# A change to a kernel

A Trainium2 kernel in Tile. Each change is traced through the code before it is run; then its result is given, and at the end why.

## The inputs

From the reference program:

~~~python
D_MODEL = 2048
BATCH = 1
SEQ = 256
DEPTH = 2
N_EVEN = (DEPTH + 1) // 2
N_ODD = DEPTH // 2
CONV_DIM = D_MODEL // 2
CONV_GROUPS = 16
CONV_WIDTH = 3
DIFF_HEADS = 8
DIFF_D = (D_MODEL // 2) // (2 * DIFF_HEADS)
DIFF_V = 2 * DIFF_D
DIFF_QK = DIFF_HEADS * 2 * DIFF_D
HYB_IN = 3 * CONV_DIM + 2 * DIFF_QK + DIFF_HEADS * DIFF_V
HYB_OUT = CONV_DIM + DIFF_HEADS * DIFF_V
FOX_HEADS = 16
FOX_D = D_MODEL // FOX_HEADS
FOX_IN = 3 * D_MODEL + FOX_HEADS
D_FF = 4 * D_MODEL
Q_BLOCK = 128
EPS = 1e-6
kernel_name = "hybrid_shortconv_diffattn_fox_sqrelu"
_drawn_inputs = setup_inputs
def setup_inputs(seed: int = 0) -> dict:
    key = jax.random.key(seed)
    ks = jax.random.split(key, 20)
    nrm = jax.random.normal
    f32 = jnp.float32
    D = D_MODEL
    return {
        "x": nrm(ks[0], (BATCH, SEQ, D), f32),
        "norm1_g": 1.0 + 0.02 * nrm(ks[1], (DEPTH, D), f32),
        "norm2_g": 1.0 + 0.02 * nrm(ks[2], (DEPTH, D), f32),
        "hyb_w_in": nrm(ks[3], (N_EVEN, D, HYB_IN), f32) * D ** -0.5,
        "hyb_conv_w": nrm(ks[4], (N_EVEN, CONV_WIDTH, CONV_DIM), f32) * CONV_WIDTH ** -0.5,
        "hyb_dq_g": 1.0 + 0.02 * nrm(ks[5], (N_EVEN, DIFF_D), f32),
        "hyb_dk_g": 1.0 + 0.02 * nrm(ks[6], (N_EVEN, DIFF_D), f32),
        "hyb_lq1": 0.1 * nrm(ks[7], (N_EVEN, DIFF_D), f32),
        "hyb_lk1": 0.1 * nrm(ks[8], (N_EVEN, DIFF_D), f32),
        "hyb_lq2": 0.1 * nrm(ks[9], (N_EVEN, DIFF_D), f32),
        "hyb_lk2": 0.1 * nrm(ks[10], (N_EVEN, DIFF_D), f32),
        "hyb_subln_g": 1.0 + 0.02 * nrm(ks[11], (N_EVEN, DIFF_V), f32),
        "hyb_w_out": nrm(ks[12], (N_EVEN, HYB_OUT, D), f32) * HYB_OUT ** -0.5,
        "fox_w_in": nrm(ks[13], (N_ODD, D, FOX_IN), f32) * D ** -0.5,
        "fox_b_f": 3.0 + 0.5 * nrm(ks[14], (N_ODD, FOX_HEADS), f32),
        "fox_q_g": 1.0 + 0.02 * nrm(ks[15], (N_ODD, FOX_D), f32),
        "fox_k_g": 1.0 + 0.02 * nrm(ks[16], (N_ODD, FOX_D), f32),
        "fox_w_out": nrm(ks[17], (N_ODD, D, D), f32) * D ** -0.5,
        "mlp_w1": nrm(ks[18], (DEPTH, D, D_FF), f32) * D ** -0.5,
        "mlp_w2": nrm(ks[19], (DEPTH, D_FF, D), f32) * D_FF ** -0.5,
    }
def setup_inputs(seed=0):
    import zlib
    import numpy as np
    out = dict(_drawn_inputs(seed))
    spreads = {}
    factors = {'norm2_g': 2.74,
     'hyb_dq_g': 5.763,
     'hyb_dk_g': 5.745,
     'hyb_lk1': 200.0,
     'hyb_lq2': 8.0,
     'hyb_lk2': 8.0,
     'hyb_subln_g': 5.418,
     'fox_q_g': 105.232,
     'fox_k_g': 105.605,
     'hyb_lq1': 64.0,
     'fox_b_f': 26.384}
    for name, (base, spread) in spreads.items():
        noise = np.random.default_rng([zlib.crc32(name.encode()), seed]).standard_normal(out[name].shape)
        drawn = base * np.exp(spread * noise) if base else spread * noise
        out[name] = __import__('jax').numpy.asarray(drawn.astype(out[name].dtype))
    for name, factor in factors.items():
        out[name] = (out[name] * factor).astype(out[name].dtype)
    return out
~~~

## The kernel

This version passes the check below.

~~~python
import math
from contextlib import ExitStack
import concourse.bass as bass
import concourse.tile as tile
from concourse import mybir
from concourse._compat import with_exitstack
F32 = mybir.dt.float32
F32R = mybir.dt.float32r
AF = mybir.ActivationFunctionType
ALU = mybir.AluOpType
AX = mybir.AxisListType
PSUM = bass.MemoryType.PSUM
DRAM = bass.MemoryType.DRAM
P = 128
D = 2048
KT = D // P
CW = 512
NCH = D // CW
EPS = 1e-6
NEG = -1e30
@with_exitstack
def trunk_kernel(
    ctx: ExitStack,
    tc: tile.TileContext,
    x, norm1_g, norm2_g, hyb_w_in, hyb_conv_w, hyb_dq_g, hyb_dk_g,
    hyb_lq1, hyb_lk1, hyb_lq2, hyb_lk2, hyb_subln_g, hyb_w_out,
    fox_w_in, fox_b_f, fox_q_g, fox_k_g, fox_w_out, mlp_w1, mlp_w2, eye,
    out,
):
    nc = tc.nc
    const = ctx.enter_context(tc.tile_pool(name="const", bufs=1))
    resid = ctx.enter_context(tc.tile_pool(name="resid", bufs=1))
    actp = ctx.enter_context(tc.tile_pool(name="actp", bufs=9))
    wraw = ctx.enter_context(tc.tile_pool(name="wraw", bufs=3))
    wspl = ctx.enter_context(tc.tile_pool(name="wspl", bufs=3))
    qkv = ctx.enter_context(tc.tile_pool(name="qkv", bufs=2))
    work = ctx.enter_context(tc.tile_pool(name="work", bufs=2))
    small = ctx.enter_context(tc.tile_pool(name="small", bufs=2))
    dram = ctx.enter_context(tc.tile_pool(name="dram", bufs=1, space=DRAM))
    accp = ctx.enter_context(tc.tile_pool(name="accp", bufs=4, space=PSUM))
    tpp = ctx.enter_context(tc.tile_pool(name="tpp", bufs=4, space=PSUM))
    xall = resid.tile([P, NCH, 2, CW], F32, name="xr")
    xr = [xall[:, n] for n in range(NCH)]
    xv = x[0].rearrange("(t p) d -> p t d", p=P)
    ident = const.tile([P, P], F32, name="ident")
    nc.scalar.dma_start(ident, eye)
    grow = work.tile([P, 2 * P], F32, name="y")[:32, :P]
    nc.sync.dma_start(grow, norm1_g.rearrange("l (k p) -> (l k) p", p=P))
    for t in range(2):
        nc.sync.dma_start(xr[0][:, t, :], xv[:, t, 0:CW])
    nc.scalar.preload_act_table_set("natural_log_exp_and_others")
    g1 = const.tile([P, 32], F32, name="g1")
    ps = tpp.tile([P, CW], F32, name="tp")
    nc.tensor.transpose(ps[:, :32], grow, ident[:32, :32])
    nc.scalar.copy(g1, ps[:, :32])
    NROW = 61
    sv = const.tile([P, NROW], F32, name="sv")
    def gcol(which, l, kt):
        c = l * KT + kt
        return g1[:, c:c + 1] if which == 0 else sv[:, c:c + 1]
    pending = []
    late = []
    def flush():
        while late:
            late.pop(0)()
    def step():
        while pending:
            try:
                next(pending[0])
                return True
            except StopIteration:
                pending.pop(0)
        return False
    def until(done):
        while not done():
            assert step()
    def rsqrt(out_t, ss, inv_n, n):
        v = small.tile([P, n], F32, name=f"rv{n}")
        nc.vector.tensor_scalar(v, ss, inv_n, EPS, ALU.mult, ALU.add)
        y = small.tile([P, n], F32, name=f"ry{n}")
        nc.scalar.activation(y, v, AF.Ln)
        nc.scalar.activation(y, y, AF.Exp, scale=-0.5)
        t = small.tile([P, n], F32, name=f"rt{n}")
        nc.vector.tensor_tensor(t, y, y, ALU.mult)
        nc.vector.scalar_tensor_tensor(t, t, -0.5, v, ALU.mult, ALU.mult)
        nc.vector.scalar_tensor_tensor(out_t, t, 1.5, y, ALU.add, ALU.mult)
    class ActT:
        def __init__(self, row):
            self.row = row
            self.left = 4
            self.both = actp.tile([P, 4, 2, 2 * P], F32R, name="act")
            self.hi = self.both[:, :, 0, :]
            self.lo = self.both[:, :, 1, :]
        def split(self, sel, src, scalar, n):
            hi, lo = self.hi[sel], self.lo[sel]
            if scalar is None:
                nc.scalar.copy(hi, src)
                nc.vector.tensor_tensor(lo, src, hi.bitcast(F32), ALU.subtract)
            else:
                nc.scalar.activation(hi, src, AF.Copy, scale=scalar)
                nc.vector.scalar_tensor_tensor(lo, src, scalar, hi.bitcast(F32), ALU.mult, ALU.subtract)
            self.left -= n
    def split_w(src, shape=(4, CW), parts=1):
        n = src.shape[1]
        wh = wspl.tile([P, *shape], F32R, name="wh")[:, :n]
        wl = wspl.tile([P, *shape], F32R, name="wl")[:, :n]
        for i in range(parts):
            s = slice(i * n // parts, (i + 1) * n // parts)
            nc.scalar.copy(wh[:, s], src[:, s])
            nc.vector.tensor_tensor(wl[:, s], src[:, s], wh[:, s].bitcast(F32), ALU.subtract)
        return wh, wl
    def gemm(acts, w, c0, first=False):
        acc = []
        total = 4 * len(acts)
        i = 0
        for ai, a in enumerate(acts):
            raw = wraw.tile([P, 4, CW], F32, name="raw")
            src = w[a.row:a.row + CW, c0:c0 + CW].rearrange("(k p) n -> p k n", p=P)
            if first and ai == 0:
                for h in range(2):
                    nc.sync.dma_start(raw[:, 2 * h:2 * h + 2, :], src[:, 2 * h:2 * h + 2, :])
            else:
                nc.sync.dma_start(raw, src)
            wh, wl = split_w(raw, parts=2 if first else 1)
            if i == 0:
                flush()
                acc += [accp.tile([P, CW], F32, name="acc") for _ in range(2)]
            until(lambda: a.left <= 0)
            for h in range(2):
                for t in range(2):
                    ts = slice(t * P, (t + 1) * P)
                    for k in (2 * h, 2 * h + 1):
                        st, sp = i + k == 0, i + k == total - 1
                        nc.tensor.matmul(acc[t], a.hi[:, k, ts], wh[:, k, :], start=st, stop=False)
                        nc.tensor.matmul(acc[t], a.hi[:, k, ts], wl[:, k, :], start=False, stop=False)
                        nc.tensor.matmul(acc[t], a.lo[:, k, ts], wh[:, k, :], start=False, stop=sp)
                step()
            i += 4
        return acc
    class Norm:
        def __init__(self, which, l):
            self.which, self.l = which, l
            self.ss = small.tile([P, 2, NCH], F32, name="nss", bufs=3)
            self.acts = [ActT(n * CW) for n in range(NCH)]
            self.rstd = None
        def chunk(self, n):
            a = self.acts[n]
            for j in range(4):
                ps = tpp.tile([P, CW], F32, name="tp")
                for t in range(2):
                    nc.tensor.transpose(ps[:, t * P:(t + 1) * P], xr[n][:, t, j * P:(j + 1) * P], ident)
                a.split((slice(None), j), ps[:, :2 * P], gcol(self.which, self.l, 4 * n + j), 1)
                if j == 1:
                    yield
            for t in range(2):
                junk = work.tile([P, CW], F32, name="junk")
                nc.scalar.activation(junk, xr[n][:, t, :], AF.Square, accum_out=self.ss[:, t, n:n + 1])
            if n == NCH - 1:
                s = small.tile([P, 2], F32, name="nsum")
                nc.vector.tensor_reduce(s, self.ss, AX.X, ALU.add)
                self.rstd = small.tile([P, 2], F32, name="rstd", bufs=3)
                rsqrt(self.rstd, s, 1.0 / D, 2)
            yield
        def finish(self):
            until(lambda: self.rstd is not None)
        def r(self, t):
            self.finish()
            return self.rstd[:, t:t + 1]
    qk_tile = []
    def proj(nm, w, c0, name, first=False):
        acc = gemm(nm.acts, w, c0, first)
        if name == "q":
            qk_tile.append(qkv.tile([P, 4, CW], F32, name="qk"))
        o = qkv.tile([P, 2, CW], F32, name="v") if name == "v" else \
            qk_tile[-1][:, (0 if name == "q" else 2):(2 if name == "q" else 4), :]
        for t in range(2):
            nc.scalar.activation(o[:, t, :], acc[t], AF.Copy, scale=nm.r(t))
        return o
    lam_init = 0.8 - 0.6 * math.exp(-0.3 * 0)
    gains = const.tile([P, 3], F32, name="gains")
    mask = const.tile([P, 3 * P], F32, name="mask")
    ones = const.tile([P, P], F32, name="ones")
    triu = const.tile([P, P], F32, name="triu")
    nlam = const.tile([P, 1], F32, name="nlam")
    bfb = const.tile([P, 16], F32, name="bfb")
    GP = 16 * 32 + 96
    gw = const.tile([P, KT, 16], F32, name="gw")
    gws = const.tile([P, GP], F32R, name="gws")
    def setup():
        rows = work.tile([P, 2 * P], F32, name="y")[:, :P]
        lv = work.tile([P, 12 * P], F32, name="ob", bufs=1)[:, :2 * P].rearrange("p (v d) -> p v d", v=4)
        nc.scalar.dma_start(rows[0:32], norm2_g.rearrange("l (k p) -> (l k) p", p=P))
        nc.scalar.dma_start(rows[32:56], hyb_conv_w[0].rearrange("w (k p) -> (w k) p", p=P))
        for c in range(0, P, 64):
            nc.scalar.dma_start(rows[56:57, c:c + 64], hyb_dq_g)
            nc.scalar.dma_start(rows[57:58, c:c + 64], hyb_dk_g)
        nc.scalar.dma_start(rows[58:59], hyb_subln_g)
        nc.scalar.dma_start(rows[59:60], fox_q_g)
        nc.scalar.dma_start(rows[60:61], fox_k_g)
        for i, v in enumerate((hyb_lq1, hyb_lk1, hyb_lq2, hyb_lk2)):
            nc.scalar.dma_start(lv[:, i, :], v.broadcast_to([P, 64]))
        nc.scalar.dma_start(bfb, fox_b_f.broadcast_to([P, 16]))
        nc.scalar.dma_start(gw, fox_w_in[0, :, 3 * D:3 * D + 16].rearrange("(k p) n -> p k n", p=P))
        nc.gpsimd.memset(mask, 0.0)
        for b in (0, 2):
            nc.gpsimd.affine_select(
                out=mask[:, b * P:(b + 1) * P], in_=mask[:, b * P:(b + 1) * P], pattern=[[-1, P]],
                compare_op=ALU.is_ge, fill=NEG, base=0, channel_multiplier=1)
        nc.gpsimd.memset(ones, 1.0)
        nc.gpsimd.affine_select(
            out=triu, in_=ones, pattern=[[1, P]], compare_op=ALU.is_ge, fill=0.0, base=0,
            channel_multiplier=-1)
        yield
        yield
        ps = tpp.tile([P, CW], F32, name="tp")
        nc.tensor.transpose(ps[:, :NROW], rows[:NROW, :], ident[:NROW, :NROW])
        nc.vector.tensor_copy(sv, ps[:, :NROW])
        nc.vector.scalar_tensor_tensor(gains[:, 0:1], sv[:, 56:57], 64.0 ** -0.5, sv[:, 57:58], ALU.mult, ALU.mult)
        nc.vector.scalar_tensor_tensor(gains[:, 1:2], sv[:, 59:60], 128.0 ** -0.5, sv[:, 60:61], ALU.mult, ALU.mult)
        nc.vector.tensor_scalar(gains[:, 2:3], sv[:, 58:59], 1.0 - lam_init, None, ALU.mult)
        yield
        lp = work.tile([P, 2, P], F32, name="y")[:, :, :64]
        nc.vector.tensor_tensor(lp, lv[:, 0::2, :], lv[:, 1::2, :], ALU.mult)
        ls = small.tile([P, 2], F32, name="ls", bufs=1)
        nc.vector.tensor_reduce(ls, lp, AX.X, ALU.add)
        nc.scalar.activation(ls, ls, AF.Exp)
        nc.vector.tensor_tensor(nlam, ls[:, 1:2], ls[:, 0:1], ALU.subtract)
        nc.vector.tensor_scalar(nlam, nlam, -lam_init, None, ALU.add)
        yield
    def head_norm(tiles, hd):
        g = CW // hd
        m = len(tiles) * 2 * g
        ss = small.tile([P, m], F32, name=f"hss{m}")
        for i, q in enumerate(tiles):
            for t in range(2):
                sq = work.tile([P, CW], F32, name="junk")
                nc.scalar.activation(sq, q[:, t, :], AF.Square)
                nc.vector.tensor_reduce(
                    ss[:, (2 * i + t) * g:(2 * i + t + 1) * g],
                    sq.rearrange("p (h d) -> p h d", d=hd), AX.X, ALU.add)
            yield
        rs = small.tile([P, m], F32, name=f"hrs{m}")
        rsqrt(rs, ss, 1.0 / hd, m)
        for i, q in enumerate(tiles):
            for t in range(2):
                v = q[:, t, :].rearrange("p (h d) -> p h d", d=hd)
                s = rs[:, (2 * i + t) * g:(2 * i + t + 1) * g]
                nc.vector.tensor_tensor(v, v, s.unsqueeze(2).broadcast_to([P, g, hd]), ALU.mult)
        yield
    def qk_transposed(q, k, h, gain):
        ps = tpp.tile([P, CW], F32, name="tp")
        hs = slice(h * P, (h + 1) * P)
        for i, s in enumerate((q, k)):
            for t in range(2):
                o = (2 * i + t) * P
                nc.tensor.transpose(ps[:, o:o + P], s[:, t, hs], ident)
        qk = work.tile([P, 2, 2 * P], F32, name="qkT")
        nc.scalar.activation(qk[:, 0, :], ps[:, :2 * P], AF.Copy, scale=gain)
        nc.vector.tensor_copy(qk[:, 1, :], ps[:, 2 * P:])
        return qk
    SEG = (slice(0, P), slice(P, 3 * P))
    def prob_transposed(p):
        ps = tpp.tile([P, CW], F32, name="tp")
        for b in range(3):
            nc.tensor.transpose(ps[:, b * P:(b + 1) * P], p[:, b * P:(b + 1) * P], ident)
        pT = work.tile([P, 3 * P], F32, name="pT")
        nc.scalar.copy(pT, ps[:, :3 * P])
        return pT
    STAGES = [("T", 0), ("S", 0), ("T", 1), ("S", 1), ("P", 0), ("T", 2), ("A", 0), ("S", 2),
              ("P", 1), ("T", 3), ("A", 1), ("S", 3), ("P", 2), ("A", 2), ("P", 3), ("A", 3)]
    def diff_attention(q, k, v, a):
        yield from head_norm((q, k), 64)
        o = work.tile([P, 12 * P], F32, name="ob", bufs=1)[:, :2 * CW].rearrange("p (t d) -> p t d", t=2)
        qk, pr, pT = {}, {}, {}
        for stage, h in STAGES:
            hs = slice(h * P, (h + 1) * P)
            if stage == "T":
                qk[h] = qk_transposed(q, k, h, gains[:, 0:1])
            elif stage == "S":
                s = work.tile([P, 2, 3 * P], F32, name="s")
                for m in range(2):
                    ms = slice(64 * m, 64 * m + 64)
                    ps = tpp.tile([P, CW], F32, name="tp")
                    nc.tensor.matmul(ps[:, 0:P], qk[h][ms, 0, 0:P], qk[h][ms, 1, 0:P], start=True, stop=True)
                    nc.tensor.matmul(
                        ps[:, P:3 * P], qk[h][ms, 0, P:2 * P], qk[h][ms, 1, :], start=True, stop=True)
                    nc.vector.tensor_tensor(s[:, m, :], ps[:, :3 * P], mask, ALU.add)
                mx = small.tile([P, 2, 2], F32, name="mx")
                rs = small.tile([P, 2, 2], F32, name="rs")
                for t in range(2):
                    nc.vector.tensor_reduce(mx[:, t, :], s[:, :, SEG[t]], AX.X, ALU.max, negate=True)
                for t in range(2):
                    for m in range(2):
                        nc.scalar.activation(
                            s[:, m, SEG[t]], s[:, m, SEG[t]], AF.Exp, bias=mx[:, t, m:m + 1],
                            accum_out=rs[:, t, m:m + 1])
                ri = small.tile([P, 2, 2], F32, name="ri")
                nc.vector.reciprocal(ri, rs)
                nc.vector.tensor_scalar(ri[:, :, 1], ri[:, :, 1], nlam, None, ALU.mult)
                for t in range(2):
                    nc.vector.tensor_scalar(s[:, 1, SEG[t]], s[:, 1, SEG[t]], ri[:, t, 1:2], None, ALU.mult)
                    nc.vector.scalar_tensor_tensor(
                        s[:, 0, SEG[t]], s[:, 0, SEG[t]], ri[:, t, 0:1], s[:, 1, SEG[t]], ALU.mult, ALU.add)
                pr[h] = s[:, 0, :]
            elif stage == "P":
                pT[h] = prob_transposed(pr[h])
            else:
                po = tpp.tile([P, CW], F32, name="tp")
                nc.tensor.matmul(po[:, 0:P], pT[h][:, 0:P], v[:, 0, hs], start=True, stop=True)
                nc.tensor.matmul(po[:, P:2 * P], pT[h][:, P:2 * P], v[:, 0, hs], start=True, stop=False)
                nc.tensor.matmul(po[:, P:2 * P], pT[h][:, 2 * P:3 * P], v[:, 1, hs], start=False, stop=True)
                nc.scalar.copy(o[:, :, hs], po[:, :2 * P].rearrange("p (t d) -> p t d", t=2))
            yield
        yield from head_norm((o,), P)
        for h in range(0, 4, 2):
            ps = tpp.tile([P, CW], F32, name="tp")
            for j in range(2):
                for t in range(2):
                    c = (2 * j + t) * P
                    nc.tensor.transpose(ps[:, c:c + P], o[:, t, (h + j) * P:(h + j + 1) * P], ident)
            a.split((slice(None), slice(h, h + 2)), ps.rearrange("p (k t) -> p k t", k=2), gains[:, 2:3], 2)
            yield
    def conv_mixer(c, u, b, half, a):
        for t in range(2):
            nc.vector.tensor_tensor(c[:, t, :], c[:, t, :], u[:, t, :], ALU.mult)
        yield
        for j in range(4):
            js = slice(j * P, (j + 1) * P)
            ps = tpp.tile([P, CW], F32, name="tp")
            for i, s in enumerate((c, b)):
                for t in range(2):
                    o = (2 * i + t) * P
                    nc.tensor.transpose(ps[:, o:o + P], s[:, t, js], ident)
            z = work.tile([P, 2 * P + 2], F32, name="z")
            nc.vector.memset(z[:, 0:2], 0.0)
            nc.scalar.copy(z[:, 2:], ps[:, :2 * P])
            def wcol(w):
                i = 32 + w * 8 + half * 4 + j
                return sv[:, i:i + 1]
            y = work.tile([P, 2 * P], F32, name="y")
            nc.vector.tensor_scalar(y, z[:, 0:2 * P], wcol(0), None, ALU.mult)
            nc.vector.scalar_tensor_tensor(y, z[:, 1:2 * P + 1], wcol(1), y, ALU.mult, ALU.add)
            nc.vector.scalar_tensor_tensor(y, z[:, 2:2 * P + 2], wcol(2), y, ALU.mult, ALU.add)
            nc.vector.tensor_tensor(y, ps[:, 2 * P:], y, ALU.mult)
            a.split((slice(None), j), y, None, 1)
            yield
    fc = const.tile([P, 2, 16], F32, name="fc")
    fcd = dram.tile([16, 2 * P], F32, name="fcd")
    def forget_gates(nm):
        wv = gws[:, :KT * 32].rearrange("p (k n) -> p k n", n=32)
        nc.scalar.copy(gws[:, KT * 32:], ones[:, :96])
        nc.scalar.copy(wv[:, :, 0:16], gw)
        nc.vector.tensor_tensor(wv[:, :, 16:32], gw, wv[:, :, 0:16].bitcast(F32), ALU.subtract)
        yield
        acc = tpp.tile([P, CW], F32, name="tp")
        for kt in range(KT):
            a = nm.acts[kt // 4]
            lw = gws[:, kt * 32:kt * 32 + P]
            nc.tensor.matmul(acc[:, :2 * P], lw, a.hi[:, kt % 4, :], start=kt == 0, stop=False)
            nc.tensor.matmul(acc[:, :2 * P], lw, a.lo[:, kt % 4, :], start=False, stop=kt == KT - 1)
            if kt % 8 == 7:
                yield
        ft = work.tile([P, 2 * P], F32, name="y")[:32, :]
        nc.vector.tensor_copy(ft, acc[:32, :2 * P])
        yield
        ps = tpp.tile([P, CW], F32, name="tp")
        for t in range(2):
            nc.tensor.transpose(ps[:, t * 32:(t + 1) * 32], ft[:, t * P:(t + 1) * P], ident[:32, :32])
        f = small.tile([P, 2, 32], F32, name="ff", bufs=1)
        nc.vector.tensor_copy(f, ps[:, :64].rearrange("p (t h) -> p t h", t=2))
        nm.finish()
        z = small.tile([P, 2, 16], F32, name="fz", bufs=1)
        nc.vector.tensor_tensor(z, f[:, :, 0:16], f[:, :, 16:32], ALU.add)
        for t in range(2):
            nc.vector.scalar_tensor_tensor(z[:, t, :], z[:, t, :], nm.r(t), bfb, ALU.mult, ALU.add)
        e = small.tile([P, 2, 16], F32, name="fe", bufs=1)
        u = small.tile([P, 2, 16], F32, name="fu", bufs=1)
        d = small.tile([P, 2, 16], F32, name="fd", bufs=1)
        nc.vector.tensor_scalar(e, z, -1.0, None, ALU.mult)
        nc.vector.tensor_tensor(e, e, z, ALU.min)
        nc.scalar.activation(e, e, AF.Exp)
        nc.vector.tensor_scalar(u, e, 1.0, None, ALU.add)
        nc.vector.scalar_tensor_tensor(d, u, -1.0, e, ALU.add, ALU.subtract)
        r = small.tile([P, 2, 16], F32, name="fr", bufs=1)
        nc.vector.reciprocal(r, u)
        nc.vector.tensor_tensor(d, d, r, ALU.mult)
        nc.scalar.activation(u, u, AF.Ln)
        nc.vector.tensor_tensor(u, u, d, ALU.subtract)
        lf = small.tile([P, 2, 16], F32, name="flf", bufs=1)
        nc.vector.scalar_tensor_tensor(lf, z, 0.0, u, ALU.min, ALU.subtract)
        yield
        yield
        yield
        ps = tpp.tile([P, CW], F32, name="tp")
        nc.tensor.matmul(ps[:, 0:16], triu, lf[:, 0, :], start=True, stop=True)
        nc.tensor.matmul(ps[:, 16:32], ones, lf[:, 0, :], start=True, stop=False)
        nc.tensor.matmul(ps[:, 16:32], triu, lf[:, 1, :], start=False, stop=True)
        nc.vector.tensor_copy(fc, ps[:, :32].rearrange("p (t h) -> p t h", t=2))
        yield
        ps = tpp.tile([P, CW], F32, name="tp")
        for t in range(2):
            nc.tensor.transpose(ps[:16, t * P:(t + 1) * P], fc[:, t, :], ident)
        ct = work.tile([P, 2 * P], F32, name="y")[:16, :]
        nc.vector.tensor_scalar(ct, ps[:16, :2 * P], -1.0, None, ALU.mult)
        nc.scalar.dma_start(fcd, ct)
        yield
    def fox_attention(q, k, v, g, a):
        bias = work.tile([P, 12 * P], F32, name="ob", bufs=1).rearrange("p (h b t) -> p h b t", h=4, b=3)
        src = fcd[4 * g:4 * g + 4, :].unsqueeze(0)
        nc.scalar.dma_start(bias[:, :, 0, :], src[:, :, 0:P].broadcast_to([P, 4, P]))
        nc.scalar.dma_start(
            bias[:, :, 1:3, :].rearrange("p h b t -> p h (b t)"), src.broadcast_to([P, 4, 2 * P]))
        tri = mask[:, 0:P].unsqueeze(1).broadcast_to([P, 4, P])
        for b in (0, 2):
            nc.gpsimd.tensor_tensor(bias[:, :, b, :], bias[:, :, b, :], tri, ALU.add)
        bv = bias.rearrange("p h b t -> p h (b t)")
        yield from head_norm((q, k), P)
        qk, pr, pT = {}, {}, {}
        for stage, h in STAGES:
            hs = slice(h * P, (h + 1) * P)
            if stage == "T":
                qk[h] = qk_transposed(q, k, h, gains[:, 1:2])
            elif stage == "S":
                ps = tpp.tile([P, CW], F32, name="tp")
                nc.tensor.matmul(ps[:, 0:P], qk[h][:, 0, 0:P], qk[h][:, 1, 0:P], start=True, stop=True)
                nc.tensor.matmul(ps[:, P:3 * P], qk[h][:, 0, P:2 * P], qk[h][:, 1, :], start=True, stop=True)
                s = work.tile([P, 2, 3 * P], F32, name="s")[:, 0, :]
                mx = small.tile([P, 2], F32, name="fmx")
                rs = small.tile([P, 2], F32, name="frs")
                for t in range(2):
                    nc.vector.scalar_tensor_tensor(
                        s[:, SEG[t]], bv[:, h, SEG[t]], fc[:, t, 4 * g + h:4 * g + h + 1], ps[:, SEG[t]],
                        ALU.add, ALU.add)
                    nc.vector.tensor_reduce(mx[:, t:t + 1], s[:, SEG[t]], AX.X, ALU.max, negate=True)
                    nc.scalar.activation(
                        s[:, SEG[t]], s[:, SEG[t]], AF.Exp, bias=mx[:, t:t + 1], accum_out=rs[:, t:t + 1])
                ri = small.tile([P, 2], F32, name="fri")
                nc.vector.reciprocal(ri, rs)
                for t in range(2):
                    nc.vector.tensor_scalar(s[:, SEG[t]], s[:, SEG[t]], ri[:, t:t + 1], None, ALU.mult)
                pr[h] = s
            elif stage == "P":
                pT[h] = prob_transposed(pr[h])
            else:
                po = tpp.tile([P, CW], F32, name="tp")
                nc.tensor.matmul(po[:, 0:2 * P], v[:, 0, hs], pT[h][:, 0:2 * P], start=True, stop=False)
                nc.tensor.matmul(po[:, P:2 * P], v[:, 1, hs], pT[h][:, 2 * P:3 * P], start=False, stop=True)
                a.split((slice(None), h), po[:, :2 * P], None, 1)
            yield
    def out_proj(acts, w, nxt):
        for part in (acts[:-1], acts[-1:]):
            for n in range(NCH):
                acc = gemm(part, w, n * CW)
                for t in range(2):
                    nc.vector.tensor_tensor(xr[n][:, t, :], acc[t], xr[n][:, t, :], ALU.add)
                if len(part) == 1:
                    pending.append(nxt.chunk(n))
    def gemm_t(acts, w, c0):
        acc = []
        for c in range(2):
            raw = wraw.tile([P, 8, 2 * P], F32, name="raw")
            r0 = c * 8 * P
            nc.sync.dma_start(raw, w[r0:r0 + 8 * P, c0:c0 + 2 * P].rearrange("(k p) n -> p k n", p=P))
            wh, wl = split_w(raw, (8, 2 * P))
            if c == 0:
                flush()
                acc += [accp.tile([P, CW], F32, name="acc") for _ in range(2)]
            for h in range(2):
                a = acts[2 * c + h]
                until(lambda: a.left <= 0)
                for f in range(2):
                    fs = slice(f * P, (f + 1) * P)
                    for k in range(4):
                        st = c + h + k == 0
                        nc.tensor.matmul(
                            acc[f], wh[:, 4 * h + k, fs], a.both[:, k, :, :].rearrange("p s t -> p (s t)"), start=st, stop=False)
                    for k in range(4):
                        sp = (c, h, k) == (1, 1, 3)
                        nc.tensor.matmul(acc[f][:, 2 * P:], wl[:, 4 * h + k, fs], a.hi[:, k, :], start=False, stop=sp)
                step()
        return acc
    KINDS = "SCSCSCCC"
    class PairS:
        def __init__(self):
            self.t = actp.tile([P, 8, 2, P], F32R, name="act")
        def fill(self, f):
            nc.vector.tensor_tensor(f[:, 4:6], f[:, 0:2], f[:, 1:4:2], ALU.subtract)
            nc.vector.tensor_tensor(f[:, 6], f[:, 5], f[:, 0], ALU.subtract)
            nc.vector.tensor_tensor(f[:, 7], f[:, 2], f[:, 6], ALU.add)
            nc.scalar.copy(self.t[:, :, 0, :], f)
            nc.vector.tensor_tensor(self.t[:, :, 1, :], f, self.t[:, :, 0, :].bitcast(F32), ALU.subtract)
        def part(self, i):
            return self.t[:, i, 0, :], self.t[:, i, 1, :]
    class PairC:
        def __init__(self, t):
            self.t = t
        def fill(self, f):
            f = f[:, :4].rearrange("p (k t) n -> p k (t n)", k=2)
            nc.scalar.copy(self.t[:, :, 0, :], f)
            nc.vector.tensor_tensor(self.t[:, :, 1, :], f, self.t[:, :, 0, :].bitcast(F32), ALU.subtract)
        def part(self, k, t):
            ts = slice(t * P, (t + 1) * P)
            return self.t[:, k, 0, ts], self.t[:, k, 1, ts]
    def hidden(nm, w, c0):
        pairs, half = [], None
        for i, kind in enumerate(KINDS):
            acc = gemm_t(nm.acts, w, c0 + 2 * i * P)
            if kind == "S":
                p = PairS()
            elif half is not None:
                p, half = PairC(half), None
            elif "C" in KINDS[i + 1:]:
                t = actp.tile([P, 4, 2, 2 * P], F32R, name="act")
                p, half = PairC(t[:, :2]), t[:, 2:]
            else:
                p = PairC(qkv.tile([P, 2, 2, 2 * P], F32R, name="v"))
            pairs.append(p)
            def take(acc=acc, p=p):
                f = qkv.tile([P, 4, CW], F32, name="qk")[:, :2].rearrange("p a (f n) -> p (a f) n", n=P)
                for j in range(2):
                    fj = f[:, 2 * j:2 * j + 2].rearrange("p t n -> p (t n)")
                    nc.scalar.copy(fj, acc[j][:, 2 * P:])
                    nc.vector.tensor_tensor(fj, acc[j][:, :2 * P], fj, ALU.add)
                f4 = f[:, :4].rearrange("p t n -> p (t n)")
                nc.vector.scalar_tensor_tensor(f4, f4, 0.0, f4, ALU.max, ALU.mult)
                p.fill(f)
            late.append(take)
        return pairs
    def products(acc, a, b, started, last):
        nc.tensor.matmul(acc, a[0], b[0], start=not started, stop=False)
        nc.tensor.matmul(acc, a[0], b[1], start=False, stop=False)
        nc.tensor.matmul(acc, a[1], b[0], start=False, stop=last)
    def gemm_pair(pairs, w, r0, n, r2, done):
        B = {}
        live = set()
        for i, (kind, p) in enumerate(zip(KINDS, pairs)):
            raw = wraw.tile([P, 4, CW], F32, name="raw")
            nc.sync.dma_start(
                raw.rearrange("p (k h) n -> p k (h n)", k=2),
                w[r0 + 2 * i * P:r0 + 2 * (i + 1) * P, n * CW:(n + 2) * CW].rearrange("(k p) n -> p k n", p=P))
            more = KINDS[i + 1:]
            if kind == "S":
                T = qkv.tile([P, 4, CW], F32, name="qk")
                nc.vector.tensor_tensor(
                    T[:, 0:2], raw[:, 1:3], raw[:, 0:1].broadcast_to([P, 2, CW]), ALU.add)
                nc.vector.tensor_tensor(T[:, 2], T[:, 1], raw[:, 1], ALU.add)
                nc.vector.tensor_tensor(T[:, 3], T[:, 2], raw[:, 3], ALU.add)
                wa, wb = split_w(raw[:, 1:4]), split_w(T)
            else:
                wa = split_w(raw)
            if i == 0:
                flush()
                for nm in ("P2", "Q3", "Q4", "X"):
                    B[nm] = accp.tile([P, CW], F32, name="acc")
                for nm in ("P1", "Q5", "P7", "P6"):
                    B[nm] = tpp.tile([P, CW], F32, name="tp")
            def mul(bank, a, ws, j, last):
                products(B[bank], a, (ws[0][:, j, :], ws[1][:, j, :]), bank in live, last)
                live.add(bank)
            if kind == "S":
                for bank, f, ws, j in (
                        ("P1", 0, wa, 0), ("P2", 2, wa, 2), ("Q3", 7, wa, 1),
                        ("Q5", 5, wb, 0), ("P7", 4, wb, 1), ("P6", 6, wb, 2), ("Q4", 3, wb, 3)):
                    mul(bank, p.part(f), ws, j, "S" not in more and bank in ("P1", "Q5", "P7", "P6"))
            else:
                for k in range(2):
                    for bank, t, h in (("P2", 0, 1), ("Q3", 0, 0), ("X", 1, 0), ("Q4", 1, 1)):
                        mul(bank, p.part(k, t), wa, 2 * k + h, not more and k == 1)
            if i == KINDS.rindex("S") + 1:
                E = qkv.tile([P, 4, CW], F32, name="qk")
                nc.scalar.copy(E[:, 3], B["P1"])
                nc.vector.tensor_tensor(E[:, 2], B["P6"], E[:, 3], ALU.add)
                nc.vector.tensor_tensor(E[:, 1], B["P7"], E[:, 2], ALU.add)
                nc.vector.tensor_tensor(
                    E[:, 0:3:2], B["Q5"].unsqueeze(1).broadcast_to([P, 2, CW]), E[:, 1:3], ALU.subtract)
                for t in (1, 0):
                    x2 = xall[:, n:n + 2, t, :]
                    e = E[:, 2 - 2 * t:4 - 2 * t]
                    nc.vector.scalar_tensor_tensor(x2, e, r2[:, t:t + 1], x2, ALU.mult, ALU.add)
                done(0)
            step()
        def final():
            for bank, m, t in (("P2", n + 1, 0), ("Q3", n, 0), ("X", n, 1), ("Q4", n + 1, 1)):
                nc.vector.scalar_tensor_tensor(
                    xr[m][:, t, :], B[bank], r2[:, t:t + 1], xr[m][:, t, :], ALU.mult, ALU.add)
                done(1, m, t)
        late.append(final)
    def mlp(nm, l, nxt):
        ov = out[0].rearrange("(t p) d -> p t d", p=P)
        r2 = None
        for g in range(4):
            pairs = hidden(nm, mlp_w1[l], g * D)
            if g == 0:
                r2 = small.tile([P, 2], F32, name="r2", bufs=3)
                for t in range(2):
                    nc.vector.tensor_tensor(r2[:, t:t + 1], nm.r(t), nm.r(t), ALU.mult)
            for n in (0, 2):
                def done(stage, m=None, t=None, n=n, g=g):
                    if g != 3:
                        return
                    if nxt is None:
                        if stage == 1:
                            q = nc.sync if t == 0 else nc.scalar
                            q.dma_start(ov[:, t, m * CW:(m + 1) * CW], xr[m][:, t, :])
                    elif n == 2 and stage == 0:
                        pending.extend([nxt.chunk(0), nxt.chunk(1)])
                    elif n == 2 and (m, t) == (n + 1, 1):
                        pending.extend([nxt.chunk(2), nxt.chunk(3)])
                gemm_pair(pairs, mlp_w2[l], g * D, n, r2, done)
        if nxt is None:
            flush()
    def load_x(n):
        if n > 0:
            nc.sync.dma_start(xr[n], xv[:, :, n * CW:(n + 1) * CW])
        yield from nm.chunk(n)
    nm = Norm(0, 0)
    pending += [load_x(n) for n in range(NCH)] + [setup()]
    w = hyb_w_in[0]
    C = 1024
    acts = []
    for g in range(2):
        q = proj(nm, w, 3 * C + g * CW, "q", first=g == 0)
        k = proj(nm, w, 4 * C + g * CW, "k")
        v = proj(nm, w, 5 * C + g * CW, "v")
        acts.append(ActT(C + g * CW))
        pending.append(diff_attention(q, k, v, acts[-1]))
    for g in range(2):
        c = proj(nm, w, C + g * CW, "q")
        u = proj(nm, w, 2 * C + g * CW, "k")
        b = proj(nm, w, g * CW, "v")
        acts.append(ActT(g * CW))
        pending.append(conv_mixer(c, u, b, g, acts[-1]))
    nm2 = Norm(1, 0)
    out_proj(acts, hyb_w_out[0], nm2)
    nm = Norm(0, 1)
    mlp(nm2, 0, nm)
    w = fox_w_in[0]
    acts = []
    for g in range(4):
        q = proj(nm, w, g * CW, "q")
        if g == 0:
            pending.append(forget_gates(nm))
        k = proj(nm, w, D + g * CW, "k")
        v = proj(nm, w, 2 * D + g * CW, "v")
        acts.append(ActT(g * CW))
        pending.append(fox_attention(q, k, v, g, acts[-1]))
    nm2 = Norm(1, 1)
    out_proj(acts, fox_w_out[0], nm2)
    mlp(nm2, 1, None)
_INS = ["x", "norm1_g", "norm2_g", "hyb_w_in", "hyb_conv_w", "hyb_dq_g", "hyb_dk_g",
        "hyb_lq1", "hyb_lk1", "hyb_lq2", "hyb_lk2", "hyb_subln_g", "hyb_w_out",
        "fox_w_in", "fox_b_f", "fox_q_g", "fox_k_g", "fox_w_out", "mlp_w1", "mlp_w2"]
_OUTS = [((1, 256, 2048), "float32")]
def kernel(**inputs):
    import numpy as _np
    import concourse.bacc as _bacc
    import concourse.tile as _tile
    from concourse import mybir as _mybir
    from concourse.bass_utils import run_bass_kernel_spmd as _run
    nc = _bacc.Bacc("TRN2", target_bir_lowering=False, num_devices=1, dynamic_dma_scratch_size=1024)
    arrays, args = {}, []
    for name in _INS:
        a = _np.ascontiguousarray(inputs[name])
        arrays[f"in_{name}_dram"] = a
        args.append(nc.dram_tensor(f"in_{name}_dram", a.shape, _mybir.dt.from_np(a.dtype), kind="ExternalInput").ap())
    arrays["eye_dram"] = _np.eye(P, dtype=_np.float32)
    args.append(nc.dram_tensor("eye_dram", (P, P), _mybir.dt.float32, kind="ExternalInput").ap())
    for i, (shape, dtype) in enumerate(_OUTS):
        dt = _mybir.dt.from_np(_np.dtype(dtype))
        args.append(nc.dram_tensor(f"out_{i}_dram", shape, dt, kind="ExternalOutput").ap())
    with _tile.TileContext(nc) as tc:
        trunk_kernel(tc, *args)
    r = _run(nc, [arrays], core_ids=[0])
    got = tuple(r.results[0][f"out_{i}_dram"] for i in range(len(_OUTS)))
    return got[0]
~~~

## The check

Each version is built for the chip and then run in the instruction-level simulator with its race detector on. The run must end, and the outputs must be finite and agree with the reference within bounds. A version can fail by a data race, a semaphore race, a deadlock, NaN or inf, wrong values, a read of memory that it has not written, or a refusal by the build. The simulator fills memory that was never written with NaN and refuses most reads of bytes that still belong to an earlier tile. Tile gives a tile its slot at its first write; tiles of one tag take their slots in the order in which the code first writes them, while other ready work may be reordered; a deadlock over slots is found when the kernel is built. The race detector takes semaphore waits and drains, with what follows from them, as order. Queue order serves between TensorE's matmuls and transposes, except in the row-tile case below; on another engine it does not order a compute instruction's write after an earlier compute instruction's read, whatever the distance. It also counts as data races, when nothing orders them, two engines on one PSUM bank and 32-partition quadrant, reads included; two matmuls from different row tiles of one tiling mode into one bank and quadrant; and two Pool instructions in which different Q7 cores both read or both write the same 16 partitions, the cores being counted from each operand's start partition. A wait on an engine's compute instruction covers its earlier compute instructions. Most reads of SBUF or PSUM bytes last written under another tensor's name are refused, padding included.

## Change 1, to the kernel above

~~~diff
--- before.py
+++ after.py
@@ -184,8 +184,6 @@
     nlam = const.tile([P, 1], F32, name="nlam")
     bfb = const.tile([P, 16], F32, name="bfb")
     GP = 16 * 32 + 96
-    gw = const.tile([P, KT, 16], F32, name="gw")
-    gws = const.tile([P, GP], F32R, name="gws")
     def setup():
         rows = work.tile([P, 2 * P], F32, name="y")[:, :P]
         lv = work.tile([P, 12 * P], F32, name="ob", bufs=1)[:, :2 * P].rearrange("p (v d) -> p v d", v=4)
@@ -200,7 +198,6 @@
         for i, v in enumerate((hyb_lq1, hyb_lk1, hyb_lq2, hyb_lk2)):
             nc.scalar.dma_start(lv[:, i, :], v.broadcast_to([P, 64]))
         nc.scalar.dma_start(bfb, fox_b_f.broadcast_to([P, 16]))
-        nc.scalar.dma_start(gw, fox_w_in[0, :, 3 * D:3 * D + 16].rearrange("(k p) n -> p k n", p=P))
         nc.gpsimd.memset(mask, 0.0)
         for b in (0, 2):
             nc.gpsimd.affine_select(
@@ -347,6 +344,11 @@
     fc = const.tile([P, 2, 16], F32, name="fc")
     fcd = dram.tile([16, 2 * P], F32, name="fcd")
     def forget_gates(nm):
+        gt = actp.tile([P, 16 * P], F32R, name="act")
+        gws = gt[:, :GP]
+        gw = work.tile([P, 2 * P], F32, name="y").rearrange("p (k n) -> p k n", n=16)
+        nc.scalar.dma_start(gw, fox_w_in[0, :, 3 * D:3 * D + 16].rearrange("(k p) n -> p k n", p=P))
+        yield
         wv = gws[:, :KT * 32].rearrange("p (k n) -> p k n", n=32)
         nc.scalar.copy(gws[:, KT * 32:], ones[:, :96])
         nc.scalar.copy(wv[:, :, 0:16], gw)
@@ -479,7 +481,7 @@
                         nc.tensor.matmul(acc[f][:, 2 * P:], wl[:, 4 * h + k, fs], a.hi[:, k, :], start=False, stop=sp)
                 step()
         return acc
-    KINDS = "SCSCSCCC"
+    KINDS = "SCSDSCSC"
     class PairS:
         def __init__(self):
             self.t = actp.tile([P, 8, 2, P], F32R, name="act")
@@ -509,7 +511,7 @@
                 p = PairS()
             elif half is not None:
                 p, half = PairC(half), None
-            elif "C" in KINDS[i + 1:]:
+            elif i < 3:
                 t = actp.tile([P, 4, 2, 2 * P], F32R, name="act")
                 p, half = PairC(t[:, :2]), t[:, 2:]
             else:
@@ -533,11 +535,23 @@
     def gemm_pair(pairs, w, r0, n, r2, done):
         B = {}
         live = set()
+        def load(i):
+            raw = wraw.tile([P, 4, CW], F32, name="raw")
+            src = w[r0 + 2 * i * P:r0 + 2 * (i + 1) * P, n * CW:(n + 2) * CW].rearrange("(k p) n -> p k n", p=P)
+            nc.sync.dma_start(raw.rearrange("p (k h) n -> p k (h n)", k=2), src)
+            if KINDS[i] != "D":
+                return raw, None
+            wl = wspl.tile([P, 4, CW], F32R, name="wl")
+            nc.scalar.activation(wl, raw, AF.Copy, scale=-1.0)
+            for k in range(2):
+                nc.gpsimd.dma_start(
+                    wl.rearrange("p (k h) n -> p k (h n)", k=2)[:, k], src[:, k], accum_op=ALU.add)
+            return raw, wl
+        ahead = {}
         for i, (kind, p) in enumerate(zip(KINDS, pairs)):
-            raw = wraw.tile([P, 4, CW], F32, name="raw")
-            nc.sync.dma_start(
-                raw.rearrange("p (k h) n -> p k (h n)", k=2),
-                w[r0 + 2 * i * P:r0 + 2 * (i + 1) * P, n * CW:(n + 2) * CW].rearrange("(k p) n -> p k n", p=P))
+            raw, wl = ahead.pop(i, None) or load(i)
+            if KINDS[i + 1:i + 2] == "D":
+                ahead[i + 1] = load(i + 1)
             more = KINDS[i + 1:]
             if kind == "S":
                 T = qkv.tile([P, 4, CW], F32, name="qk")
@@ -546,6 +560,9 @@
                 nc.vector.tensor_tensor(T[:, 2], T[:, 1], raw[:, 1], ALU.add)
                 nc.vector.tensor_tensor(T[:, 3], T[:, 2], raw[:, 3], ALU.add)
                 wa, wb = split_w(raw[:, 1:4]), split_w(T)
+            elif kind == "D":
+                wa = wspl.tile([P, 4, CW], F32R, name="wh"), wl
+                nc.scalar.copy(wa[0], raw)
             else:
                 wa = split_w(raw)
             if i == 0:
@@ -562,6 +579,13 @@
                         ("P1", 0, wa, 0), ("P2", 2, wa, 2), ("Q3", 7, wa, 1),
                         ("Q5", 5, wb, 0), ("P7", 4, wb, 1), ("P6", 6, wb, 2), ("Q4", 3, wb, 3)):
                     mul(bank, p.part(f), ws, j, "S" not in more and bank in ("P1", "Q5", "P7", "P6"))
+            elif kind == "D":
+                for q in (0, 2, 1):
+                    for k in range(2):
+                        for bank, t, h in (("P2", 0, 1), ("Q3", 0, 0), ("X", 1, 0), ("Q4", 1, 1)):
+                            nc.tensor.matmul(
+                                B[bank], p.part(k, t)[q // 2], wa[q % 2][:, 2 * k + h, :], start=bank not in live, stop=False)
+                            live.add(bank)
             else:
                 for k in range(2):
                     for bank, t, h in (("P2", 0, 1), ("Q3", 0, 0), ("X", 1, 0), ("Q4", 1, 1)):
@@ -657,7 +681,7 @@
     import concourse.tile as _tile
     from concourse import mybir as _mybir
     from concourse.bass_utils import run_bass_kernel_spmd as _run
-    nc = _bacc.Bacc("TRN2", target_bir_lowering=False, num_devices=1, dynamic_dma_scratch_size=1024)
+    nc = _bacc.Bacc("TRN2", target_bir_lowering=False, num_devices=1, dynamic_dma_scratch_size=4096)
     arrays, args = {}, []
     for name in _INS:
         a = _np.ascontiguousarray(inputs[name])
~~~

### Trace

1. The hunks in order.
 - Const pool: `gw` (1024 B per partition) and `gws` (2432 B) go.
 - `setup`: the DMA that filled `gw` goes.
 - `forget_gates`: `gt` comes from tag "act", `gws = gt[:, :GP]`, `gw` from tag "y", with a DMA and one extra yield.
 - `KINDS` becomes "SCSDSCSC"; `hidden` takes an "act" tile for a C only when `i < 3`.
 - `gemm_pair`: `load(i)`, `ahead`, and for D a `wl` made by an ACT copy scaled by -1 plus two accumulating Pool DMAs; a D branch for `wa`; a D matmul loop.
 - `dynamic_dma_scratch_size` goes from 1024 to 4096.

2. Space. Const loses 1024 + 2432 = 3456 B, both multiples of 32. The scratch gains 3072 B. `gt` is 2048 × 4 = 8192 B, equal to the other "act" tiles (4·2·256·4). `gw` is 1024 B, equal to "y". The new `wl` and `wh` keep 8192 B. The net is 384 B less than the kernel that fits, so this closes.

3. Who writes `gws` before it is read? `lw = gws[:, kt * 32:kt * 32 + P]` reaches 480 + 128 = 608 at kt = 15. Columns 512 to 607 come from `ones[:, :96]`; columns 0 to 511 come from the copy and the subtraction through `wv`. The rest of `gt` is never read. `gw` is filled whole by its DMA, 16 × 16 columns. `ones` was written in `setup`, long done. The names are the new tiles' own.

4. Does the ninth "act" slot starve in the fox layer? The live tiles are `nm.acts` (4), `gt` (1) and `acts` (up to 4), nine in all. `gt` is first written before `fox_attention(0)` runs, because `pending` is served in order. The next tiles are nm2's, first written in the second part of `out_proj`, after the last projection has read `nm.acts`. No tile waits on a later one. `fcd` is still written before any read, since the extra yield only delays the same generator.

5. Slots in `hidden`. i = 0, 2, 4, 6 are S: four "act" tiles. i = 1 takes an "act" tile and leaves a half; i = 3 (D) is not "S" and finds `half`, so it becomes `PairC(half)`. i = 5 and i = 7 find no half and fail `i < 3`, so each takes a "v" tile of 2·2·256·4 = 4096 B, the tag's size. This gives 5 "act" tiles beside 4 of the norm, nine, and 2 "v" tiles for 2 buffers. The next group's writes come after the previous group's `gemm_pair` matmuls in code order. Fox `v` tiles come after the last one too.

6. The end of the S terms moves: `KINDS.rindex("S") + 1` is now 7, the last trip. For S at i = 6, `more` is "C", so P1, Q5, P7 and P6 get their stop there. E then reads them at i = 7. Can a `step()` in trips 0 to 6 ask for a fifth "tp" while four are held? The nm2 chunks are consumed by the first `gemm_t` through `until`, and the next chunks enter at the earliest by `done(0)` for g = 3, n = 2, after E's reads. So `pending` has no tile-taking work earlier. Chunk 0 at i = 7 takes an "act" slot from the norm tiles, whose last `gemm_t` has been issued. Its `xr[0]` was finished by the n = 0 `final`, flushed at trip 0 of n = 2. `final` of n = 2 still adds chunks 2 and 3 at `(m, t) == (3, 1)`, after all four updates.

7. `ahead`. At i = 2 `KINDS[3:4]` is "D", so raw_2 then raw_3 are loaded, with wl_3. At i = 3 `ahead.pop(3, None)` gives a non-empty tuple. For "wl" (3 buffers) the order is 0a, 0b, 1, 3, 2a, 2b, 4a. wl_3 needs a tile of trip 0 released, 2a and 2b need those of trips 0 and 1; trip 2's matmuls then free 2a and 2b. "wh" runs 0a, 0b, 1, 2a, 2b, 3. "raw" runs 2, 3, 4 on three slots; raw_3 needs raw_0, already consumed. Each wait points backwards, so no cycle.

8. The D weights. `nc.scalar.activation(wl, raw, AF.Copy, scale=-1.0)` gives minus the rounded weight; the DMA adds the fp32 weight, leaving w − hi. `nc.scalar.copy(wa[0], raw)` rounds the same magnitude, so hi agrees. For k, the destination is [128, 1024] covering blocks 2k and 2k + 1, and `src[:, k]` is [128, 1024]: same order as `raw`. 1024 elements is below the Trainium skill's CCE maximum of 2048 (DMA: Bandwidth & Descriptors).

9. Is that DMA legal and ordered? The same page ties accumulate, and a cast to a float32r destination, to GpSimd; the issue is on `nc.gpsimd`. It also warns that an accumulate loses writes beside another access of the same bytes. The two DMAs touch disjoint halves, and the ACT write and the matmul reads are ordinary tile dependencies on `wl`, which get completion waits. Whether accumulation and the fp32-to-float32r cast may share one DMA, and where it rounds, the Trainium skill does not say; this stays as a residual risk. The larger scratch serves descriptors of 128 rows per DMA; nothing printed shows a shortage.

10. The D matmuls. q = 0 is hi·wh, q = 2 is lo·wh, q = 1 is hi·wl, the three terms of `products`. X is started in trip 1 by C; the other banks in trip 0, so D starts none and clears no bits. Stops are False, and C at i = 7 closes P2, Q3, X and Q4. Each row pair contributes additively whether S, C or D, so four S pairs for three leave the sum unchanged apart from rounding.

11. Nothing traced leads to a failure. The riskiest new access is the accumulate into `wl`, covered by the tile's dependency on the preceding activation and by `src[:, k]` matching the destination half. The forecast is a pass, with remaining doubt on the builder's view of that accumulating cast and on rounding.

Verdict before the run: it passes the check (chance of passing: 77 in 100).

### Result

The version passed the check. It also gave the right result on a Trainium2 chip.

## Why change 1 passed

A near version deadlocked:

~~~text
DeadlockException: Deadlock detected!
Tile act_3599 (needed by I-3615, InstTensorCopy from kernel.py::492) is waiting for a slot of tag 'act' (without tag= or offset=, a tile's tag is its name) of pool 'actp' (bufs=9); all of that tag's slots are held by act_2300, act_2301, act_2302, act_2303, act_3069, act_3159, act_3246, act_3422, act_3512.
Tile wh_3983 (needed by I-3985, InstTensorCopy from kernel.py::109) is waiting for a slot of tag 'wh' (without tag= or offset=, a tile's tag is its name) of pool 'wspl' (bufs=3); all of that tag's slots are held by wh_3911, wh_3915, wh_3942.
[cut]
~~~

From that version to this one:

~~~diff
--- before.py
+++ after.py
@@ -347,5 +347,5 @@
         gt = actp.tile([P, 16 * P], F32R, name="act")
         gws = gt[:, :GP]
-        gw = gt[:, 8 * P:10 * P].bitcast(F32).rearrange("p (k n) -> p k n", n=16)
+        gw = work.tile([P, 2 * P], F32, name="y").rearrange("p (k n) -> p k n", n=16)
         nc.scalar.dma_start(gw, fox_w_in[0, :, 3 * D:3 * D + 16].rearrange("(k p) n -> p k n", p=P))
         yield
@@ -512,5 +512,5 @@
             elif half is not None:
                 p, half = PairC(half), None
-            elif set("CD") & set(KINDS[i + 1:]):
+            elif i < 3:
                 t = actp.tile([P, 4, 2, 2 * P], F32R, name="act")
                 p, half = PairC(t[:, :2]), t[:, 2:]
~~~

The tightest count is tag "act" of `actp`, `bufs=9`. With `KINDS = "SCSDSCSC"`, the four S pairs (i = 0, 2, 4, 6) each take one tile in `PairS`. At i = 1, `elif i < 3:` takes one more and leaves a half for the D at i = 3. At i = 5 and i = 7 the test is false, so both pairs take a "v" tile. That makes five "act" tiles beside the norm's four, exactly nine.

The near version tested `set("CD") & set(KINDS[i + 1:])`. At i = 5 the remainder "SC" still holds a C, so that pair took an "act" tile too, which makes six for the pairs and ten in all. The other hunk only moves `gw`; `gt` is an "act" tile in both versions.

Its message fits: `act_3599` waits while nine tiles are held. Likely `act_2300` to `act_2303` are the norm's, `act_3069`, `act_3159`, `act_3246`, `act_3422` and `act_3512` are pairs 0, 1, 2, 4 and 5, and `act_3599` is the S pair at i = 6. The norm's tiles are read again by later groups through `hidden(nm, mlp_w1[l], g * D)`, and those groups come only after `gemm_pair` has consumed these pairs, so no slot can come free. The waiting `wh_3983` is likely a consequence. The slot limit and the wait come from the message; the tile counts come from the code.

The trace in hindsight. Step 5 decided it: five "act" tiles beside four of the norm fill the nine slots, and two "v" tiles fill that tag's two. The near message confirms how tight that count is. Steps 6 and 7 close the other slot waits: the four "tp" banks are read into E at i = 7 before that trip's `step()`, and the `ahead` load waits only on tiles of earlier trips. Step 9 left open whether one DMA may accumulate and cast to float32r, and how it rounds; the build, the check and the right result on the chip settle the first for this kernel's inputs, and its rounding left the outputs within bounds. The larger scratch was also enough in that run.

To carry over. When a change reorders a schedule string such as `KINDS`, rerun by hand the condition that chooses each tile's pool, and add the tiles held together, the norm's included, against that tag's `bufs`.
